# A change to a kernel

A Trainium2 kernel in raw Bass. Each change is traced through the code before it is run; then its result is given, and at the end why.

## The inputs

From the reference program:

~~~python
D_MODEL = 1024
BATCH = 1
SEQ = 512
DEPTH = 1
HEAD_DIM = 64
MOBA_HEADS = 8
MOBA_WIDTH = MOBA_HEADS * HEAD_DIM
MOBA_BLOCK = 256
MOBA_TOPK = 3
MOBA_Q_BLOCK = 64
ALIBI_MAX = 8.0
GLA_HEADS = 4
GLA_DK = 64
GLA_DV = 128
GLA_KEY_WIDTH = GLA_HEADS * GLA_DK
GLA_VAL_WIDTH = GLA_HEADS * GLA_DV
GLA_GATE_RANK = 16
GLA_GATE_TAU = 16.0
GLA_CHUNK = 64
MIX_WIDTH = MOBA_WIDTH + GLA_VAL_WIDTH
PROJ_WIDTH = 3 * MOBA_WIDTH + 2 * GLA_KEY_WIDTH + 2 * GLA_VAL_WIDTH + GLA_GATE_RANK
N_EXPERTS = 32
TOP_K = 4
D_EXPERT = D_MODEL
SWIGLU_ALPHA = 1.702
SWIGLU_LIMIT = 7.0
MOE_ROW_BLOCK = 128
PLE_DIM = 256
EPS = 1e-6
kernel_name = 'hybrid_moba_gla_moe_ple'
_drawn_inputs = setup_inputs
def setup_inputs(seed: int = 0) -> dict:
    key = jax.random.key(seed)
    ks = jax.random.split(key, 19)
    L = DEPTH
    def nrm(k, shape, scale):
        return jax.random.normal(k, shape, jnp.float32) * scale
    return {
        'x': nrm(ks[0], (BATCH, SEQ, D_MODEL), 1.0),
        'p': nrm(ks[1], (DEPTH, BATCH, SEQ, PLE_DIM), 1.0),
        'g_mix': 1.0 + nrm(ks[2], (L, D_MODEL), 0.01),
        'w_in': nrm(ks[3], (L, D_MODEL, PROJ_WIDTH), D_MODEL ** -0.5),
        'w_gla_gate': nrm(ks[4], (L, GLA_GATE_RANK, GLA_KEY_WIDTH), GLA_GATE_RANK ** -0.5),
        'b_gla_gate': nrm(ks[5], (L, GLA_KEY_WIDTH), 0.1),
        'g_gla_norm': 1.0 + nrm(ks[6], (L, GLA_DV), 0.01),
        'w_out': nrm(ks[7], (L, MIX_WIDTH, D_MODEL), MIX_WIDTH ** -0.5),
        'g_ffn': 1.0 + nrm(ks[8], (L, D_MODEL), 0.01),
        'w_router': nrm(ks[9], (L, D_MODEL, N_EXPERTS), D_MODEL ** -0.5),
        'b_router': nrm(ks[10], (L, N_EXPERTS), 0.01),
        'w1': nrm(ks[11], (L, N_EXPERTS, D_MODEL, 2 * D_EXPERT), D_MODEL ** -0.5),
        'b1': nrm(ks[12], (L, N_EXPERTS, 2 * D_EXPERT), 0.01),
        'w2': nrm(ks[13], (L, N_EXPERTS, D_EXPERT, D_MODEL), D_EXPERT ** -0.5),
        'b2': nrm(ks[14], (L, N_EXPERTS, D_MODEL), 0.01),
        'w_ple_gate': nrm(ks[15], (L, D_MODEL, D_MODEL), D_MODEL ** -0.5),
        'w_ple_proj': nrm(ks[16], (L, PLE_DIM, D_MODEL), PLE_DIM ** -0.5),
        'g_ple': 1.0 + nrm(ks[17], (L, D_MODEL), 0.01),
        'g_final': 1.0 + nrm(ks[18], (D_MODEL,), 0.01),
    }
def setup_inputs(seed=0):
    import zlib
    import numpy as np
    out = dict(_drawn_inputs(seed))
    spreads = {}
    factors = {'g_gla_norm': 12.562,
     'b1': 25.215,
     'b2': 96.544,
     'g_ple': 200.0,
     'g_final': 199.029,
     'g_mix': 2.981,
     'g_ffn': 11.529,
     'b_router': 13.264}
    for name, (base, spread) in spreads.items():
        noise = np.random.default_rng([zlib.crc32(name.encode()), seed]).standard_normal(out[name].shape)
        drawn = base * np.exp(spread * noise) if base else spread * noise
        out[name] = __import__('jax').numpy.asarray(drawn.astype(out[name].dtype))
    for name, factor in factors.items():
        out[name] = (out[name] * factor).astype(out[name].dtype)
    return out
~~~

## The kernel

This version passes the check below. Parts that the changes do not touch are left out, as marked.

~~~python
from contextlib import ExitStack
import concourse.bass as bass
from concourse import mybir
F32 = mybir.dt.float32
# ... lines 5 to 10 stand in the diff
P = 128
SEQ = 512
D = 1024
NT = SEQ // P
NC = D // P
HD = 64
MH = 8
GH = 4
GC = 64
RANK = 16
TAU = 16.0
NE = 32
TOPK = 4
CAP = 96
NEXTRA = SEQ * TOPK // CAP
NBLK = NE + NEXTRA
NTAB = NBLK + 1
MAXFULL = (SEQ - 1) // CAP
LIMIT = 7.0
ALPHA = 1.702
# ... lines 31 to 36 stand in the diff
                 w1, b1, w2, b2, w_ple_gate, w_ple_proj, g_ple, g_final, out):
    ctx = ExitStack()
    with ctx:
        def sb(name, shape, dt=F32):
            return ctx.enter_context(nc.sbuf_tensor(name, shape, dt))
        def sem(name):
            return ctx.enter_context(nc.semaphore(name))
# ... lines 44 to 46 left out
        W = sb("W", [P, 24576])
        w1q = W[:, 0:16384].rearrange("p (q c n) -> p q c n", q=4, c=NC)
        w2h = W[:, 16384:24576].rearrange("p (f n) -> p f n", f=NC)
        def in_w(at, *shape):
# ... lines 51 to 54 left out
            return v.rearrange("p (a b) -> p a b", a=shape[0]) if len(shape) == 2 else v
        aT = in_w(0, NC, SEQ)
        qT = in_w(4096, 4, SEQ)
        kT = in_w(6144, 4, SEQ)
        xs = in_w(4096, NT, D)
# ... lines 60 to 67 stand in the diff
        kraw = in_w(19456, 2, SEQ)
        G = in_w(20480, 2, SEQ)
# ... lines 70 to 73 left out
        yg = in_w(0, 16, D)
        ple_in = in_w(16384, NT, D)
# ... lines 76 to 129 stand in the diff
        rsg = sb("rsg", [P, GH])
        nmax = sb("nmax", [P, NT * MH])
# ... lines 132 to 136 left out
        idxf = sb("idxf", [P, NT, TOPK])
        ex4 = sb("ex4", [P, NT, TOPK])
# ... lines 139 to 145 stand in the diff
        xbase = sb("xbase", [P, NE])
        Bs = sb("Bs", [P, NT * TOPK])
        Js = sb("Js", [P, NT * TOPK])
# ... lines 149 to 158 stand in the diff
        small_in = sem("small_in")
        bias_in = sem("bias_in")
        wst_in = [sem("wst_in0"), sem("wst_in1")]
# ... lines 162 to 168 stand in the diff
        dve_step = sem("dve_step")
        turned = sem("turned")
        turned_out = sem("turned_out")
        x_rstd = sem("x_rstd")
        ms_ready = sem("ms_ready")
        rstd_ready = sem("rstd_ready")
# ... lines 175 to 237 left out
        ple_stored = sem("ple_stored")
        blocks_done = sem("blocks_done")
        xg_in = sem("xg_in")
        zero_ready = sem("zero_ready")
# ... lines 242 to 253 stand in the diff
        tail_in = sem("tail_in")
        h2_ready = sem("h2_ready")
# ... lines 256 to 270 left out
        NGRP = 37
        slope = [2.0 ** (-8.0 * (h + 1) / MH) for h in range(MH)]
# ... lines 273 to 285 stand in the diff
            n = eng.value_load(tab[0:1, NEXTRA:NEXTRA + 1], min_val=0, max_val=NEXTRA)
            with eng.If(n > 0):
                with eng.Fori(0, n) as i:
                    body(i)
            return n
        block = ctx.enter_context(nc.Block())
        @block.sync
        def _(sp):
            for t in range(NT):
                sp.dma_start(H[:, t], x[0, t * P:(t + 1) * P, :]).then_inc(x_in[t], 16)
            sp.dma_start(vraw[0:8, :], g_mix[0].rearrange("(c p) -> c p", p=P)).then_inc(vec_in, 16)
            sp.dma_start(vraw[8:16, :], g_ffn[0].rearrange("(c p) -> c p", p=P)).then_inc(vec_in, 16)
            sp.dma_start(vraw[16:18, :], b_gla_gate[0].rearrange("(c p) -> c p", p=P)).then_inc(vec_in, 16)
            sp.dma_start(vraw[18:19, :], g_gla_norm).then_inc(vec_in, 16)
# ... lines 300 to 307 stand in the diff
            sp.wait_ge(zero_ready, 1)
            sp.dma_start(y_rows[NE * CAP:, :].rearrange("(i r) n -> r i n", r=CAP), zero.unsqueeze(1).to_broadcast([CAP, NEXTRA, D])).then_inc(y_zeroed, 16)
            wo_v = w_out[0].rearrange("(c p) n -> p c n", p=P)
            for n in range(2):
                sp.wait_ge(proj, GRP[CH[4 + n][0]] + 4)
                sp.dma_start(wst[:, n], wo_v[:, :, n * 512:(n + 1) * 512]).then_inc(wst_in[n], 16)
            sp.wait_ge(tg_done, NT)
            sp.wait_ge(on_ready, NT)
            load_expert(sp, 0, 0, False)
# ... lines 317 to 326 stand in the diff
            def body(i):
# ... lines 328 to 334 stand in the diff
                sp.wait_ge(o_ready, t + 1)
                sp.dma_start(out[0, t * P:(t + 1) * P, :], OUTB[:, t % 2]).then_inc(o_stored[t % 2], 16)
            for i in range(2):
                sp.wait_ge(o_stored[i], 16 * (NT // 2))
        @block.gpsimd
        def _(pool):
# ... lines 341 to 346 left out
            def const(ins):
                consts_made[0] += 1
                ins.then_inc(consts, 1)
                pool.wait_ge(consts, consts_made[0])
            pool.dma_start(wgate[:], w_gla_gate[0]).then_inc(small_in, 16)
            pool.dma_start(wr[:], w_router[0].rearrange("(c p) n -> p c n", p=P)).then_inc(small_in, 16)
            pool.dma_start(brow[:], b_router).then_inc(small_in, 16)
            link(pool.memset(ident[:], 0.0))
# ... lines 355 to 360 stand in the diff
            link(pool.memset(keep, 1.0))
            const(pool.memset(keep[:, 0:SEQ:GC], 0.0))
            link(pool.iota(dist[:, 0:512], [[0, GH], [1, P]], base=1, channel_multiplier=-1, allow_small_or_imprecise_dtypes=True))
            link(pool.tensor_scalar(dist[:, 0:512], dist[:, 0:512], 0.0, None, ALU.max))
            link(pool.tensor_scalar(dist[:, 0:512], dist[:, 0:512], 1.0, None, ALU.min))
# ... lines 366 to 368 left out
            for t in range(NT):
                n = (t + 1) * P
                dt_ = dist[:, dbase[t]:dbase[t] + n]
                link(pool.iota(dt_, [[1, n]], base=-t * P, channel_multiplier=-1, allow_small_or_imprecise_dtypes=True))
                const(pool.affine_select(out=dt_, in_=dt_, compare_op=ALU.is_ge, fill=MASKED * 256.0, base=t * P,
                                   pattern=[[-1, n]], channel_multiplier=1))
# ... lines 375 to 384 stand in the diff
            const(pool.memset(st[:, 0], 0.0))
            const(pool.memset(AT, 0.0))
            pool.memset(zero, 0.0).then_inc(zero_ready, 1)
            def go_rstd(t):
                pool.wait_ge(go_ss, t + 1)
                pool.tensor_tensor(rsg[:], ssg[:], mhalf[:, 0:GH], ALU.pow).then_inc(go_rs, 1)
            def h_rstd(t):
                pool.wait_ge(h_ms, t + 1)
                pool.tensor_tensor(rstd[:, 4:5], ss[:, 4:5], mhalf[:, 0:1], ALU.pow).then_inc(h_rs, 1)
# ... lines 394 to 400 left out
            pool.dma_start(gple, g_ple[0].partition_broadcast(P)).then_inc(gple_in, 16)
            for t in range(NT):
                pool.wait_ge(pp_ss, t + 1)
                link(pool.tensor_scalar(ss[:, 5:6], ss[:, 7:8], 1.0 / D, EPS, ALU.mult, ALU.add))
                pool.tensor_tensor(rstd[:, 5:6], ss[:, 5:6], mhalf[:, 0:1], ALU.pow).then_inc(pp_rs, 1)
# ... lines 406 to 408 left out
                pool.tensor_tensor(pleo[:, t], pleo[:, t], gple, ALU.mult).then_inc(ple_ready, 1)
            def gather(b):
                if b > 0:
                    pool.wait_ge(xt_done, b)
                pool.indirect_dma_start(XG, None, f_rows, bass.IndirectOffsetOnAxis(ap=tokix[:, b:b + 1].bitcast(U32), axis=0)).then_inc(xg_in, 16)
# ... lines 414 to 421 left out
            for t in range(NT):
                for k in range(TOPK):
                    s = t * TOPK + k
                    pool.indirect_dma_start(yg[:, s], None, y_rows, bass.IndirectOffsetOnAxis(ap=sloti[:, s:s + 1].bitcast(U32), axis=0)).then_inc(yg_in[t], 16)
            for t in range(NT):
                pool.wait_ge(h3_ms, t + 1)
                pool.tensor_tensor(rstd[:, 6:7], ss[:, 6:7], mhalf[:, 0:1], ALU.pow).then_inc(h3_rs, 1)
        @block.scalar
        def _(act):
            for t in range(NT):
                act.wait_ge(x_in[t], 16)
                act.activation(xs[:, t], H[:, t], ACT.Square, accum_out=ss[:, t:t + 1]).then_inc(ms_ready, 1)
            act.wait_ge(turned_out, 1)
            for g in range(NC):
                act.wait_ge(proj, g + 1)
                act.activation(aT[:, g], ps[:, g % 4], ACT.Copy, scale=vc[:, g:g + 1]).then_inc(proj_out, 1)
            def evac(g, dst, scale=1.0):
                act.wait_ge(proj, g + 1)
                act.activation(dst, ps[0:dst.shape[0], g % 4], ACT.Copy, scale=scale).then_inc(proj_out, 1)
# ... lines 441 to 470 left out
            for t in range(NT):
# ... lines 472 to 477 left out
                act.activation(rg[:, t], ps[:, g % 4], ACT.Copy).then_inc(sig_r, 1)
# ... lines 479 to 484 left out
            def pt_copy(u):
# ... lines 486 to 489 left out
                act.activation(PTs[:, u % 2, 0:n], ps[:, 6 + u % 2, 0:n], ACT.Copy).then_inc(pt_out, 1)
            def h_square(t):
# ... lines 492 to 497 left out
                act.activation(F, H[:, t], ACT.Square, accum_out=ss[:, 4:5]).then_inc(h_ss, 1)
            def store_f(t):
                act.wait_ge(f_ready, t + 1)
                act.dma_start(f_rows[t * P:(t + 1) * P, :], F).then_inc(f_stored, 16)
            for t in range(NT):
# ... lines 503 to 512 left out
                act.activation(ON, ps[:, 1], ACT.Square).then_inc(go_sq, 1)
                act.wait_ge(tm_done, t + 1)
                act.activation(actT[:, 0:4, t * P:(t + 1) * P], ps[:, 2].rearrange("p (c q) -> p c q", c=4), ACT.Copy).then_inc(tm_out, 1)
# ... lines 516 to 522 left out
            act.wait_ge(wo_done, 2 * NT)
            act.dma_start(wpp, w_ple_proj[0].rearrange("(c p) n -> p c n", p=P)).then_inc(ple_ld, 16)
# ... lines 525 to 530 stand in the diff
            for t in range(NT):
                a = 2 * (t % 2)
                pl = ps[:, a:a + 2].rearrange("p a n -> p (a n)")
                act.wait_ge(pp_done, t + 1)
# ... lines 535 to 559 stand in the diff
            def tail_norm(t):
                act.wait_ge(h3_ready, t + 1)
                if t >= 2:
                    act.wait_ge(o_stored[t % 2], 16 * (t // 2))
                act.activation(OUTB[:, t % 2], H[:, t], ACT.Square, accum_out=ssg[:, t:t + 1]).then_inc(h3_ss, 1)
            for t in range(NT):
                for i in range(2):
                    act.wait_ge(h2t_done, 2 * t + i + 1)
                    act.activation(actT[:, 4 * i:4 * i + 4, t * P:(t + 1) * P], ps[:, i].rearrange("p (c q) -> p c q", c=4),
                                   ACT.Copy).then_inc(h2t_out, 1)
# ... lines 570 to 575 left out
                act.activation(SG[:, t % 2], ps[:, a:a + 2].rearrange("p a n -> p (a n)"), ACT.Sigmoid).then_inc(gm_sig, 1)
            tail_norm(NT - 1)
        @block.tensor
        def _(pe):
            pe.wait_ge(consts, 1)
            pe.wait_ge(vec_in, 80)
            pe.transpose(ps[:, 7, 0:19], vraw, ident[0:19, 0:19]).then_inc(turned, 1)
            for c in range(NC):
                if c >= 4:
                    pe.wait_ge(proj_out, c - 3)
                for t in range(NT):
                    if c == 0:
# ... lines 588 to 601 stand in the diff
                    last = pe.matmul(dst, l, r, start=(i == 0), stop=(i == len(pairs) - 1))
                last.then_inc(inc, 1)
            pe.wait_ge(small_in, 48)
            pe.wait_ge(proj_out, NC)
            group(GRP_AG, ps[0:RANK, GRP_AG % 4], [(wag[:, c, :], aT[:, c]) for c in range(NC)])
# ... lines 607 to 610 left out
            for i, (name, _) in enumerate(CH):
                if name == "v":
                    pe.wait_ge(kt_ready, 2)
                    for hp in range(2):
                        g = GRP["ktok"] + hp
                        pe.wait_ge(proj_out, g - 3)
                        for t in range(NT):
# ... lines 618 to 624 stand in the diff
                        for h in range(GH):
                            lo = 64 * (h % 2)
                            last = pe.matmul(ps[lo:lo + 64, bank, at + (h // 2) * P:at + (h // 2 + 1) * P],
# ... lines 628 to 630 left out
                pe.wait_ge(wst_in[i % 2], 16 * (i // 2 + 1))
# ... lines 632 to 638 left out
            def mix_out(t, n, c):
                if c == 0:
                    pe.wait_ge(wst_in[n], 64)
# ... lines 642 to 650 left out
            def ffn_in(t):
# ... lines 652 to 663 left out
                pe.matmul(ps[:, 3, 0:NE], ones[0:1, :], brow[:], start=False, stop=True).then_inc(lg_done, 1)
            pe.wait_ge(proj_out, NGRP)
            pe.wait_ge(gla_kq, 6)
            pe.wait_ge(consts, 17)
# ... lines 668 to 757 left out
            for a in range(NT * TOPK):
                last = pe.matmul(ps[0:CAP, 4, 0:NTAB], ohJ[:, a, :], ohB[:, a, :], start=(a == 0), stop=(a == NT * TOPK - 1))
            last.then_inc(tok_done, 1)
            def turn_x(b):
                pe.wait_ge(xg_in, b * 16 + 16)
# ... lines 763 to 807 stand in the diff
                pe.wait_ge(h2_ready, t + 1)
                for i in range(2):
                    if t >= 1:
                        pe.wait_ge(h2t_out, 2 * t - 1 + i)
                    for c in range(4):
                        last = pe.transpose(ps[:, i, c * P:(c + 1) * P], H[:, t, (4 * i + c) * P:(4 * i + c + 1) * P], ident[:])
                    last.then_inc(h2t_done, 1)
                pe.wait_ge(h2t_out, 2 * t + 2)
                if t >= 2:
# ... lines 817 to 823 stand in the diff
        def _(dve):
# ... lines 825 to 829 left out
            def mean(i, src):
                return dve.tensor_scalar(ss[:, i:i + 1], src, 1.0 / D, EPS, ALU.mult, ALU.add)
            dve.wait_ge(turned, 1)
            dve.tensor_copy(vc[:], ps[:, 7, 0:19]).then_inc(turned_out, 1)
            dve.wait_ge(ms_ready, NT)
            dve.tensor_scalar(ss[:, 0:NT], ss[:, 0:NT], 1.0 / D, EPS, ALU.mult, ALU.add).then_inc(x_rstd, 1)
# ... lines 836 to 844 stand in the diff
            link(dve.tensor_tensor(G, G, tmpG, ALU.subtract))
            dve.wait_ge(consts, 4)
            for hp in range(2):
                dve.tensor_tensor_scan(G[:, hp], keep, G[:, hp], 0.0, ALU.mult, ALU.add).then_inc(g_ready, 1)
            dve.wait_ge(g_ready, 2)
            for hp in range(2):
                gv = G[:, hp].rearrange("p (c s) -> p c s", s=GC)
                dve.tensor_tensor(ktail[:, hp].rearrange("p (c s) -> p c s", s=GC), gv[:, :, GC - 1:GC].to_broadcast([P, 8, GC]), gv,
                                  ALU.subtract).then_inc(dg_ready, 1)
            dve.wait_ge(proj_out, GRP["qk_g"] + 4)
            dve.wait_ge(eg_ready, 1)
            for h in range(GH):
                lo = 64 * (h % 2)
                dve.tensor_tensor(qz[lo:lo + 64, h], qraw[lo:lo + 64, h // 2], eG[lo:lo + 64, h // 2], ALU.mult).then_inc(gla_kq, 1)
            dve.wait_ge(eg_neg, 1)
            for hp in range(2):
                dve.tensor_tensor(kd[:, hp], kraw[:, hp], tmpG[:, hp], ALU.mult).then_inc(gla_kq, 1)
            dve.wait_ge(dg_exp, 1)
            for hp in range(2):
                dve.tensor_tensor(ktail[:, hp], ktail[:, hp], kraw[:, hp], ALU.mult).then_inc(kt_ready, 1)
            dve.wait_ge(consts, 16)
            dve.wait_ge(kv_done, 7)
            for c in range(7):
                bank, at = 4 + c % 2 + 2 * (c // 4), 256 * ((c // 2) % 2)
                if c >= 1:
                    dve.wait_ge(st_ready, 2 * c)
                for hp in range(2):
                    dve.scalar_tensor_tensor(out=st[:, c + 1, hp], in0=st[:, c, hp], scalar=eG[:, hp, c * GC + GC - 1:c * GC + GC],
                                             in1=ps[:, bank, at + hp * P:at + (hp + 1) * P], op0=ALU.mult, op1=ALU.add).then_inc(st_ready, 1)
            for t in range(NT):
                dve.wait_ge(proj_out, GRP["r"] + t + 1)
                dve.wait_ge(sig_r, t + 1)
                dve.tensor_tensor(rg[:, t], rg[:, t], tmpG[:, 0], ALU.mult).then_inc(rg_ready, 1)
            def add_mix(t, n):
                dve.wait_ge(wo_done, 2 * t + n + 1)
                dve.tensor_tensor(H[:, t, n * 512:(n + 1) * 512], H[:, t, n * 512:(n + 1) * 512], ps[:, 3], ALU.add).then_inc(h_ready, 1)
            def ffn_rows(t):
                dve.wait_ge(h_ss, t + 1)
                mean(4, ss[:, 4:5]).then_inc(h_ms, 1)
                dve.wait_ge(h_rs, t + 1)
                dve.tensor_scalar(F, H[:, t], rstd[:, 4:5], None, ALU.mult).then_inc(f_ready, 1)
            def ffn_turned(t):
                for i in range(2):
                    dve.wait_ge(ft_done, 2 * t + i + 1)
                    dve.tensor_tensor(actT[:, 4 * i:4 * i + 4, t * P:(t + 1) * P], ps[:, i].rearrange("p (c q) -> p c q", c=4),
                                      vc[:, 8 + 4 * i:12 + 4 * i].unsqueeze(2).to_broadcast([P, 4, P]), ALU.mult).then_inc(ft_out, 1)
# ... lines 891 to 895 left out
            dve.wait_ge(consts, 17)
# ... lines 897 to 941 left out
            dve.tensor_reduce(Mk[:], oh.rearrange("p (t k) e -> p t e k", k=TOPK), AX.X, ALU.add).then_inc(mk_ready, 1)
            dve.tensor_tensor(ex4[:], top8[:, :, 0:TOPK], top8[:, :, 0:1].to_broadcast([P, NT, TOPK]), ALU.subtract).then_inc(e_in, 1)
# ... lines 944 to 984 left out
            link(dve.tensor_copy(tabf[:, NEXTRA:NEXTRA + 1], xend[0:1, NE - 1:NE]))
            link(dve.tensor_copy(tab[:], tabf[:]))
            dve.wait_ge(tok_done, 1)
            dve.tensor_copy(tokix[:], ps[0:CAP, 4, 0:NTAB]).then_inc(tab_ready, 1)
# ... lines 989 to 1022 stand in the diff
            def body(i):
                e = dve.value_load(tab[0:1, bass.ds(i, 1)], min_val=0, max_val=NE - 1)
                expert_block(i + NE, e)
            extra_blocks(dve, body)
            def tail(t):
# ... lines 1028 to 1031 left out
                dve.tensor_tensor(H[:, t], H[:, t], SG[:, t % 2], ALU.add).then_inc(h3_ready, 1)
            def last_norm(t):
# ... lines 1034 to 1036 left out
                dve.scalar_tensor_tensor(out=OUTB[:, t % 2], in0=H[:, t], scalar=rstd[:, 6:7], in1=gfin, op0=ALU.mult,
                                         op1=ALU.mult).then_inc(o_ready, 1)
# ... lines 1039 to 1065 left out
    for i, (shape, dtype) in enumerate(_OUTS):
# ... lines 1067 to 1071 left out
~~~

## The check

Each version is built for the chip and then run in the instruction-level simulator with its race detector on. The run must end, and the outputs must be finite and agree with the reference within bounds. A version can fail by a data race, a semaphore race, a deadlock, NaN or inf, wrong values, a read of memory that it has not written, or a refusal by the build. The simulator fills memory that was never written with NaN and refuses most reads of bytes that still belong to an earlier tile.

## Change 1, to the kernel above

~~~diff
--- before.py
+++ after.py
@@ -5,6 +5,7 @@
 I32 = mybir.dt.int32
 U32 = mybir.dt.uint32
 U8 = mybir.dt.uint8
+F32R = mybir.dt.float32r
 ALU = mybir.AluOpType
 ACT = mybir.ActivationFunctionType
 AX = mybir.AxisListType
@@ -31,6 +32,8 @@
 EPS = 1e-6
 MASKED = -1.0e30
 WU = 6
+PIECES = 16
+RING = 4
 SWI = 8
 PLE = 256
 def hybrid_layer(nc, x, p, g_mix, w_in, w_gla_gate, b_gla_gate, g_gla_norm, w_out, g_ffn, w_router, b_router,
@@ -60,8 +63,6 @@
         v_ = in_w(8192, NT, 512)
         vg = in_w(10240, NT, 512)
         rg = in_w(12288, NT, 512)
-        b1raw = W[0:NE, 12288:14336]
-        b2raw = W[0:NE, 14336:15360]
         qz = in_w(14336 + 1024, GH, SEQ)
         kd = in_w(17408, 2, SEQ)
         qraw = in_w(18432, 2, SEQ)
@@ -76,54 +77,17 @@
         gfin = W[:, 20480:21504]
         H = sb("H", [P, NT, D])
         actT = sb("actT", [P, NC, SEQ])
-        wst = sb("wst", [P, 2, NC, 512])
-        wpp = wst[:, 0, 0:4, :].rearrange("p a b -> p (a b)").rearrange("p (c n) -> p c n", c=2)
-        prow = wst[:, 0, 4:6, :].rearrange("p a b -> p (a b)").rearrange("p (t n) -> p t n", t=NT)
-        pT = wst[:, 0, 6:8, :]
-        pleo = wst[:, 1, :, :].rearrange("p a b -> p (a b)").rearrange("p (t n) -> p t n", t=NT)
-        M = sb("M", [P, 7680])
-        Pm = M[:, 0:2048].rearrange("p (b n) -> p b n", b=4)
-        PTs = M[:, 2048:3072].rearrange("p (b n) -> p b n", b=2)
-        AT = M[:, 3072:3584]
-        OMS = M[:, 3584:4096]
-        ON = M[:, 4096:4608]
-        st = M[:, 4608:6656].rearrange("p (c h n) -> p c h n", c=8, h=2)
-        F = M[:, 6656:7680]
-        gple = M[:, 6656:7680]
-        zero = M[0:CAP, 6656:7680]
-        oh = M[:, 0:512].rearrange("p (a e) -> p a e", e=NE)
-        prod = M[:, 512:1024].rearrange("p (a e) -> p a e", e=NE)
-        ohJ = M[:, 1024:2560].rearrange("p (a j) -> p a j", j=CAP)
-        ohB = M[:, 2560:2560 + 16 * NTAB].rearrange("p (a b) -> p a b", b=NTAB)
-        XT = M[:, 3456:4224].rearrange("p (c j) -> p c j", c=NC)
-        XG = M[0:CAP, 4608:5632]
-        HID = M[:, 0:768].rearrange("p (f j) -> p f j", f=NC)
-        T1 = M[:, 768:1152].rearrange("p (f j) -> p f j", f=4)
-        T2 = M[:, 1152:1536].rearrange("p (f j) -> p f j", f=4)
-        SIG = M[:, 1536:1920].rearrange("p (f j) -> p f j", f=4)
-        YT = M[:, 1920:2688].rearrange("p (m j) -> p m j", m=NC)
-        YR = M[0:CAP, 5632:6656]
-        SG = M[:, 0:2048].rearrange("p (b n) -> p b n", b=2)
-        OUTB = M[:, 2048:4096].rearrange("p (b n) -> p b n", b=2)
+        b12raw = actT[:].rearrange("p c n -> p (c n)")[0:2 * NE, 0:3 * D]
         ident = sb("ident", [P, P])
         before = sb("before", [P, P])
         ones = sb("ones", [P, P])
-        chunk_ok = sb("chunk_ok", [P, GH, P], U8)
-        keep = M[:, 128:640]
-        dist = sb("dist", [P, 1280])
         it_j = sb("it_j", [P, CAP])
         it_b = sb("it_b", [P, NTAB])
         tok = sb("tok", [P, NT])
         mhalf = sb("mhalf", [P, 8])
-        vraw = M[0:19, 0:P]
         vc = sb("vc", [P, 19])
         brow = sb("brow", [1, NE])
-        wag = sb("wag", [P, NC, RANK])
-        wgate = sb("wgate", [RANK, 256])
-        wr = sb("wr", [P, NC, NE])
-        agT = M[0:RANK, 2048:2560]
-        b1T = sb("b1T", [P, NC, 2, NE])
-        b2T = sb("b2T", [P, NC, NE])
+        pair = sb("pair", [2 * NE, NE])
         ss = sb("ss", [P, 8])
         rstd = sb("rstd", [P, 8])
         ssg = sb("ssg", [P, GH])
@@ -139,7 +103,6 @@
         gate = sb("gate", [P, NT, TOPK])
         s4 = sb("s4", [P, NT])
         Mk = sb("Mk", [P, NT, NE])
-        full, has, Jm = (M[:, a:a + NT * NE].rearrange("p (t e) -> p t e", t=NT) for a in (5376, 5504, 5632))
         cnt = sb("cnt", [P, NE])
         extra = sb("extra", [P, NE])
         xend = sb("xend", [P, NE])
@@ -149,10 +112,54 @@
         slotf = sb("slotf", [P, NT * TOPK])
         sloti = sb("sloti", [P, NT * TOPK], I32)
         tokix = sb("tokix", [CAP, NTAB], I32)
-        xcmp = M[0:1, 4608:4608 + NEXTRA * NE].rearrange("p (b e) -> p b e", b=NEXTRA)
         held = sb("held", [1, 1])
         tabf = sb("tabf", [1, NEXTRA + 1])
         tab = sb("tab", [1, NEXTRA + 1], I32)
+        def scope(*shapes):
+            with ExitStack() as held_here:
+                return [held_here.enter_context(nc.sbuf_tensor(name, shape, dt)) for name, shape, dt in shapes]
+        dist, chunk_ok, wag, wgate, wr, AT, OMS, M, wst = scope(
+            ("dist", [P, 1280], F32),
+            ("chunk_ok", [P, GH, P], U8),
+            ("wag", [P, NC, RANK], F32), ("wgate", [RANK, 256], F32), ("wr", [P, NC, NE], F32),
+            ("AT", [P, 512], F32), ("OMS", [P, 512], F32), ("M", [P, 6656], F32),
+            ("wst", [P, 2, NC, 512], F32))
+        AT, OMS = AT[:], OMS[:]
+        wpp = wst[:, 0, 0:4, :].rearrange("p a b -> p (a b)").rearrange("p (c n) -> p c n", c=2)
+        prow = wst[:, 0, 4:6, :].rearrange("p a b -> p (a b)").rearrange("p (t n) -> p t n", t=NT)
+        pT = wst[:, 0, 6:8, :]
+        pleo = wst[:, 1, :, :].rearrange("p a b -> p (a b)").rearrange("p (t n) -> p t n", t=NT)
+        Pm = M[:, 0:2048].rearrange("p (b n) -> p b n", b=4)
+        PTs = M[:, 2048:3072].rearrange("p (b n) -> p b n", b=2)
+        vraw = M[0:19, 0:P]
+        keep = M[:, 128:640]
+        agT = M[0:RANK, 2048:2560]
+        ON = M[:, 3072:3584]
+        st = M[:, 3584:5632].rearrange("p (c h n) -> p c h n", c=8, h=2)
+        F = M[:, 5632:6656]
+        gple = M[:, 5632:6656]
+        zero = M[0:CAP, 5632:6656]
+        oh = M[:, 0:512].rearrange("p (a e) -> p a e", e=NE)
+        prod = M[:, 512:1024].rearrange("p (a e) -> p a e", e=NE)
+        ohJ = M[:, 1024:2560].rearrange("p (a j) -> p a j", j=CAP)
+        ohB = M[:, 2560:2560 + 16 * NTAB].rearrange("p (a b) -> p a b", b=NTAB)
+        xcmp = M[0:1, 3584:3584 + NEXTRA * NE].rearrange("p (b e) -> p b e", b=NEXTRA)
+        full, has, Jm = (M[:, a:a + NT * NE].rearrange("p (t e) -> p t e", t=NT) for a in (4256, 4384, 4512))
+        BB, M2, XTh, XTl, sel, WS = scope(
+            ("BB", [2 * NE, 3 * D], F32R),
+            ("M2", [P, 5376], F32),
+            ("XTh", [P, NC, CAP], F32R), ("XTl", [P, NC, CAP], F32R),
+            ("sel", [2 * NE, CAP], F32R),
+            ("WS", [P, RING, 2, 2, 512], F32R))
+        HIDT = M2[:, 0:768].rearrange("p (f j) -> p f j", f=NC)
+        T1, T2, SIG = M2[0:CAP, 768:1024], M2[0:CAP, 1024:1280], M2[0:CAP, 1280:1536]
+        HIDr = M2[0:CAP, 1536:2560]
+        YR = M2[0:CAP, 2560:3584]
+        XTf = M2[:, 3584:4352].rearrange("p (c j) -> p c j", c=NC)
+        XG = M2[0:CAP, 4352:5376]
+        TL, wpg = scope(("TL", [P, 10080], F32), ("wpg", [P, 2, NC, 512], F32))
+        SG = TL[:, 0:2048].rearrange("p (b n) -> p b n", b=2)
+        OUTB = TL[:, 2048:4096].rearrange("p (b n) -> p b n", b=2)
         ps = ctx.enter_context(nc.psum_tensor("ps", [P, 8, 512], F32))
         x_in = [sem(f"x_in{t}") for t in range(NT)]
         vec_in = sem("vec_in")
@@ -162,7 +169,6 @@
         ple_ld = sem("ple_ld")
         gple_in = sem("gple_in")
         w_in_s = [sem(f"w_unit_in{u}") for u in range(WU)]
-        w_used = sem("w_used")
         consts = sem("consts")
         pool_step = sem("pool_step")
         act_step = sem("act_step")
@@ -242,12 +248,24 @@
         y_zeroed = sem("y_zeroed")
         xt_done = sem("xt_done")
         xt_ready = sem("xt_ready")
+        xh_ready = sem("xh_ready")
+        xl_ready = sem("xl_ready")
+        bb_hi = sem("bb_hi")
+        bb_ready = sem("bb_ready")
+        sel_ready = sem("sel_ready")
+        pair_ready = sem("pair_ready")
+        w_hi = sem("w_hi")
+        w_lo = sem("w_lo")
+        piece_used = sem("piece_used")
+        w2_used = sem("w2_used")
+        h1_done = sem("h1_done")
         moe_step = sem("moe_step")
         glu_min = sem("glu_min")
         sig_done = sem("sig_done")
-        hid_done = sem("hid_done")
-        yt_ready = sem("yt_ready")
-        yr_done = sem("yr_done")
+        hid_ready = sem("hid_ready")
+        th_done = sem("th_done")
+        ht_out = sem("ht_out")
+        y_done = sem("y_done")
         yr_out = sem("yr_out")
         y_stored = sem("y_stored")
         yg_in = [sem(f"yg_in{t}") for t in range(NT)]
@@ -273,13 +291,15 @@
         dbase = [0, 128, 384, 768]
         def load_expert(sp, b, e, guard):
             for u in range(WU):
-                if guard:
-                    sp.wait_ge(w_used, b * WU + (u + 1 - WU))
                 if u < 4:
+                    if guard:
+                        sp.wait_ge(w_lo, b * PIECES + (4 * (u + 1) - PIECES))
                     src = w1[0, bass.ds(e, 1), :, u * 512:(u + 1) * 512].rearrange("o (c p) n -> p (o c) n", p=P)
                     sp.dma_start(w1q[:, u], src).then_inc(w_in_s[u], 16)
                 else:
                     k = u - 4
+                    if guard:
+                        sp.wait_ge(w2_used, b * 2 + (k - 1))
                     src = w2[0, bass.ds(e, 1), k * 512:(k + 1) * 512, :].rearrange("o (c p) n -> p (o c) n", p=P)
                     sp.dma_start(w2h[:, 4 * k:4 * k + 4], src).then_inc(w_in_s[u], 16)
         def extra_blocks(eng, body):
@@ -300,8 +320,6 @@
             sp.dma_start(wag[:], w_in_v[:, :, 3072:3088]).then_inc(vec_in, 16)
             for i in range(2):
                 sp.dma_start(wst[:, i], w_in_v[:, :, CH[i][1]:CH[i][1] + 512]).then_inc(wst_in[i], 16)
-            sp.dma_start(b1raw, b1[0]).then_inc(bias_in, 16)
-            sp.dma_start(b2raw, b2[0]).then_inc(bias_in, 16)
             for i in range(2, 6):
                 sp.wait_ge(proj, GRP[CH[i - 2][0]] + 4)
                 sp.dma_start(wst[:, i % 2], w_in_v[:, :, CH[i][1]:CH[i][1] + 512]).then_inc(wst_in[i % 2], 16)
@@ -317,10 +335,6 @@
             sp.wait_ge(ple_ready, NT)
             for t in range(NT):
                 sp.dma_start(ple_rows[t * P:(t + 1) * P, :], pleo[:, t]).then_inc(ple_stored, 16)
-            sp.wait_ge(ple_stored, 16 * NT)
-            wg_v = w_ple_gate[0].rearrange("(c p) n -> p c n", p=P)
-            for n in range(2):
-                sp.dma_start(wst[:, n], wg_v[:, :, n * 512:(n + 1) * 512]).then_inc(wst_in[n], 16)
             with sp.Fori(1, NE) as b:
                 load_expert(sp, b, b, True)
             sp.wait_ge(tab_ready, 1)
@@ -328,7 +342,11 @@
                 e = sp.value_load(tab[0:1, bass.ds(i, 1)], min_val=0, max_val=NE - 1)
                 load_expert(sp, i + NE, e, True)
             n = extra_blocks(sp, body)
-            sp.wait_ge(w_used, (n + NE) * WU)
+            sp.wait_ge(piece_used, (n + NE) * PIECES)
+            wg_v = w_ple_gate[0].rearrange("(c p) n -> p c n", p=P)
+            for i in range(2):
+                sp.dma_start(wpg[:, i], wg_v[:, :, i * 512:(i + 1) * 512]).then_inc(wst_in[i], 16)
+            sp.wait_ge(w2_used, (n + NE) * 2)
             sp.dma_start(ple_in, ple_rows.rearrange("(t p) n -> p t n", p=P)).then_inc(tail_in, 16)
             sp.dma_start(gfin, g_final.partition_broadcast(P)).then_inc(tail_in, 16)
             for t in range(NT):
@@ -355,6 +373,9 @@
             const(pool.affine_select(out=ident[:], in_=ident[:], compare_op=ALU.not_equal, fill=1.0, base=0,
                                pattern=[[-1, P]], channel_multiplier=1))
             const(pool.memset(mhalf[:], -0.5))
+            pool.wait_ge(x_rstd, 1)
+            pool.tensor_tensor(rstd[:, 0:NT], ss[:, 0:NT], mhalf[:, 0:NT], ALU.pow).then_inc(rstd_ready, 1)
+            pool.wait_ge(rstd_ready, 1)
             link(pool.memset(ones[:], 1.0))
             const(pool.affine_select(out=before[:], in_=ones[:], compare_op=ALU.is_gt, fill=0.0, base=0,
                                pattern=[[1, P]], channel_multiplier=-1))
@@ -375,10 +396,6 @@
             const(pool.iota(it_j[:], [[1, CAP]], base=0, channel_multiplier=0, allow_small_or_imprecise_dtypes=True))
             const(pool.iota(it_b[:], [[1, NTAB]], base=0, channel_multiplier=0, allow_small_or_imprecise_dtypes=True))
             const(pool.iota(tok[:], [[P, NT]], base=0, channel_multiplier=1, allow_small_or_imprecise_dtypes=True))
-            pool.wait_ge(consts, 2)
-            pool.wait_ge(x_rstd, 1)
-            pool.tensor_tensor(rstd[:, 0:NT], ss[:, 0:NT], mhalf[:, 0:NT], ALU.pow).then_inc(rstd_ready, 1)
-            pool.wait_ge(turned_out, 2)
             for h in range(GH):
                 lo = 64 * (1 - h % 2)
                 const(pool.memset(qz[lo:lo + 64, h, :], 0.0))
@@ -525,6 +542,9 @@
             act.dma_start(prow, p[0, 0].rearrange("(t p) n -> p t n", p=P)).then_inc(ple_ld, 16)
             act.wait_ge(e_in, 1)
             act.activation(ex4[:], ex4[:], ACT.Exp).then_inc(e_out, 1)
+            for i in range(2):
+                act.dma_start(b12raw[i * NE:(i + 1) * NE, 0:2 * D], b1[0]).then_inc(bias_in, 16)
+                act.dma_start(b12raw[i * NE:(i + 1) * NE, 2 * D:3 * D], b2[0]).then_inc(bias_in, 16)
             for c in range(2):
                 act.wait_ge(pt2_done, c + 1)
                 act.activation(pT[:, c], ps[:, 4 + c], ACT.Copy).then_inc(pt2_out, 1)
@@ -535,25 +555,65 @@
                 act.activation(pleo[:, t], pl, ACT.Square, accum_out=ss[:, 7:8]).then_inc(pp_ss, 1)
                 act.wait_ge(pp_rs, t + 1)
                 act.activation(pleo[:, t], pl, ACT.Copy, scale=rstd[:, 5:6]).then_inc(pp_out, 1)
-            def sigmoid(b, hf):
-                act.wait_ge(glu_min, b * 2 + (hf + 1))
+            act.wait_ge(bias_in, 64)
+            act.activation(BB[:], b12raw, ACT.Copy).then_inc(bb_hi, 1)
+            def split_hi(b, p, first=False):
+                q, k = p // RING, p % RING
+                if k == 0:
+                    act.wait_ge(w_in_s[q], b * 16 + 16)
+                if not first:
+                    act.wait_ge(piece_used, b * PIECES + (p + 1 - RING))
+                act.activation(WS[:, k, 0], w1q[:, q, 2 * k:2 * k + 2], ACT.Copy).then_inc(w_hi, 1)
+            def split_x(b):
+                act.wait_ge(xt_ready, b * 2 + 2)
+                act.activation(XTh[:], XTf, ACT.Copy).then_inc(xh_ready, 1)
+            def sigmoid(b, q, first):
+                act.wait_ge(glu_min, b * 4 + (q + 1))
+                if q > 0 or not first:
+                    act.wait_ge(hid_ready, b * 4 + q)
                 act.activation(SIG, T1, ACT.Sigmoid, scale=ALPHA).then_inc(sig_done, 1)
-            def store_y(b):
-                act.wait_ge(yr_done, b + 1)
+            def hidden_out(b, g, first):
+                act.wait_ge(th_done, b * 2 + (g + 1))
+                if not first:
+                    act.wait_ge(w2_used, b * 2 + (g - 1))
+                act.activation(HIDT[:, 4 * g:4 * g + 4], ps[:, 6 + g, 0:4 * CAP].rearrange("p (f j) -> p f j", f=4),
+                               ACT.Copy).then_inc(ht_out, 1)
+            def store_y(b, first=False):
+                act.wait_ge(y_done, b + 1)
+                if not first:
+                    act.wait_ge(y_stored, b * 16)
                 for i in range(2):
-                    act.activation(YR[:, i * 512:(i + 1) * 512], ps[0:CAP, 6 + i], ACT.Copy).then_inc(yr_out, 1)
+                    act.activation(YR[:, i * 512:(i + 1) * 512], ps[0:CAP, 4 + i], ACT.Copy).then_inc(yr_out, 1)
                 act.wait_ge(yr_out, b * 2 + 2)
                 act.dma_start(y_rows[bass.ds(b * CAP, CAP), :], YR).then_inc(y_stored, 16)
-            sigmoid(0, 0)
-            sigmoid(0, 1)
-            def body(b):
-                sigmoid(b, 0)
-                store_y(b - 1)
-                sigmoid(b, 1)
-                act.wait_ge(y_stored, b * 16)
-            with act.Fori(1, NE) as b:
-                body(b)
-            n = extra_blocks(act, lambda i: body(i + NE))
+            def expert_block(b, first=False, second=False):
+                if not first:
+                    for p in range(0, 4):
+                        split_hi(b, p)
+                    store_y(b - 1, second)
+                for p in range(4, 8):
+                    split_hi(b, p)
+                sigmoid(b, 0, first)
+                for p in range(8, 12):
+                    split_hi(b, p)
+                sigmoid(b, 1, first)
+                for p in range(12, 16):
+                    split_hi(b, p)
+                sigmoid(b, 2, first)
+                hidden_out(b, 0, first)
+                sigmoid(b, 3, first)
+                act.wait_ge(h1_done, b * 4 + 4)
+                split_x(b + 1)
+                hidden_out(b, 1, first)
+            act.wait_ge(ple_stored, 16 * NT)
+            for k in range(RING):
+                split_hi(0, k, True)
+            split_x(0)
+            expert_block(0, True)
+            expert_block(1, False, True)
+            with act.Fori(2, NE) as b:
+                expert_block(b)
+            n = extra_blocks(act, lambda i: expert_block(i + NE))
             store_y(n + (NE - 1))
             act.wait_ge(y_stored, (n + NE) * 16)
             act.activation(held[:], tok[0:1, 0:1], ACT.Copy).then_inc(blocks_done, 1)
@@ -588,14 +648,6 @@
                         pe.wait_ge(xs_ready, t + 1)
                     last = pe.transpose(ps[:, c % 4, t * P:(t + 1) * P], xs[:, t, c * P:(c + 1) * P], ident[:])
                 last.then_inc(proj, 1)
-            pe.wait_ge(bias_in, 32)
-            for c in range(NC):
-                for s in range(2):
-                    at = (c * 2 + s) * NE
-                    last = pe.transpose(ps[:, 5, at:at + NE], b1raw[:, 2 * c * P + s:2 * (c + 1) * P:2], ident[0:NE, 0:NE])
-            for c in range(NC):
-                last = pe.transpose(ps[:, 6, c * NE:(c + 1) * NE], b2raw[:, c * P:(c + 1) * P], ident[0:NE, 0:NE])
-            last.then_inc(turned, 1)
             def group(g, dst, pairs, inc=proj):
                 pe.wait_ge(proj_out, g - 3)
                 for i, (l, r) in enumerate(pairs):
@@ -618,7 +670,6 @@
                             last = pe.transpose(ps[:, g % 4, t * P:(t + 1) * P], ktail[:, hp, t * P:(t + 1) * P], ident[:])
                         last.then_inc(proj, 1)
                     pe.wait_ge(proj_out, GRP["ktok"] + 2)
-                    pe.wait_ge(turned_out, 3)
                     for c in range(7):
                         t, r = c // 2, GC * (c % 2)
                         bank, at = 4 + c % 2 + 2 * (t // 2), 256 * (t % 2)
@@ -763,45 +814,58 @@
                 for c in range(NC):
                     last = pe.transpose(ps[:, 6 + c // 4, (c % 4) * CAP:(c % 4 + 1) * CAP], XG[:, c * P:(c + 1) * P], ident[0:CAP, 0:CAP])
                 last.then_inc(xt_done, 1)
-            def turn_y(b):
-                pe.wait_ge(yt_ready, b * 2 + 2)
-                for m in range(NC):
-                    last = pe.transpose(ps[0:CAP, 6 + m // 4, (m % 4) * P:(m % 4 + 1) * P], YT[:, m, :], ident[:])
-                last.then_inc(yr_done, 1)
+            def hidden_quarter(b, q, first):
+                for k in range(RING):
+                    pe.wait_ge(w_lo, b * PIECES + (RING * q + k + 1))
+                    if k == 0 and q == 0:
+                        pe.wait_ge(xl_ready, b + 1)
+                    if k == 0 and not first:
+                        pe.wait_ge(hid_ready, b * 4 + (q - 3))
+                    for cc in range(2):
+                        c = 2 * k + cc
+                        pe.matmul(ps[0:CAP, q], XTh[:, c], WS[:, k, 0, cc], start=(c == 0), stop=False)
+                        pe.matmul(ps[0:CAP, q], XTh[:, c], WS[:, k, 1, cc], start=False, stop=False)
+                        last = pe.matmul(ps[0:CAP, q], XTl[:, c], WS[:, k, 0, cc], start=False, stop=False)
+                    last.then_inc(piece_used, 1)
+                if q == 0:
+                    pe.wait_ge(sel_ready, b + 1)
+                    if first:
+                        pe.wait_ge(bb_ready, 1)
+                pe.matmul(ps[0:CAP, q], sel[:], BB[:, q * 512:(q + 1) * 512], start=False, stop=True).then_inc(h1_done, 1)
+            def turn_hidden(b, g):
+                pe.wait_ge(hid_ready, b * 4 + (2 * g + 2))
+                for f in range(4 * g, 4 * g + 4):
+                    last = pe.transpose(ps[:, 6 + g, (f % 4) * CAP:(f % 4 + 1) * CAP], HIDr[:, f * P:(f + 1) * P], ident[0:CAP, 0:CAP])
+                last.then_inc(th_done, 1)
             def expert_block(b, first):
-                pe.wait_ge(xt_ready, b * 2 + 2)
-                for q in range(4):
-                    pe.wait_ge(w_in_s[q], b * 16 + 16)
-                    if not first and q % 2 == 0:
-                        pe.wait_ge(hid_done, b * 2 + (q // 2 - 1))
-                    for jj in range(2):
-                        j = 2 * q + jj
-                        for s in range(2):
-                            for c in range(NC):
-                                last = pe.matmul(ps[:, 2 * (j // 4) + s, (j % 4) * CAP:(j % 4 + 1) * CAP],
-                                                 w1q[:, q, c, 256 * jj + s:256 * (jj + 1):2], XT[:, c], start=(c == 0), stop=(c == NC - 1))
-                    last.then_inc(w_used, 1)
-                    if q == 1 and not first:
-                        turn_y(b - 1)
+                hidden_quarter(b, 0, first)
+                turn_x(b + 1)
+                hidden_quarter(b, 1, first)
+                hidden_quarter(b, 2, first)
+                pe.wait_ge(xt_ready, b * 2 + 4)
+                turn_hidden(b, 0)
+                hidden_quarter(b, 3, first)
                 if not first:
                     pe.wait_ge(yr_out, b * 2)
-                turn_x(b + 1)
                 for f in range(NC):
+                    if f == 3:
+                        turn_hidden(b, 1)
                     if f % 4 == 0:
                         pe.wait_ge(w_in_s[4 + f // 4], b * 16 + 16)
-                        pe.wait_ge(hid_done, b * 2 + (f // 4 + 1))
-                    for m in range(NC):
-                        last = pe.matmul(ps[:, 4 + m // 4, (m % 4) * CAP:(m % 4 + 1) * CAP], w2h[:, f, m * P:(m + 1) * P], HID[:, f],
-                                         start=(f == 0 and m % 4 == 0), stop=(f == NC - 1), skip_group_check=True)
+                        pe.wait_ge(ht_out, b * 2 + (f // 4 + 1))
+                    for n in range(2):
+                        last = pe.matmul(ps[0:CAP, 4 + n], HIDT[:, f], w2h[:, f, n * 512:(n + 1) * 512], start=(f == 0), stop=False)
                     if f % 4 == 3:
-                        last.then_inc(w_used, 1)
+                        last.then_inc(w2_used, 1)
+                for n in range(2):
+                    last = pe.matmul(ps[0:CAP, 4 + n], sel[:], BB[:, 2 * D + n * 512:2 * D + (n + 1) * 512], start=False, stop=True)
+                last.then_inc(y_done, 1)
             pe.wait_ge(pp_out, NT)
             turn_x(0)
             expert_block(0, True)
             with pe.Fori(1, NE) as b:
                 expert_block(b, False)
-            n = extra_blocks(pe, lambda i: expert_block(i + NE, False))
-            turn_y(n + (NE - 1))
+            extra_blocks(pe, lambda i: expert_block(i + NE, False))
             pe.wait_ge(wst_in[0], 80)
             pe.wait_ge(wst_in[1], 80)
             for t in range(NT):
@@ -817,7 +881,7 @@
                     pe.wait_ge(gm_sig, t - 1)
                 for n in range(2):
                     for c in range(NC):
-                        last = pe.matmul(ps[:, 2 + 2 * (t % 2) + n], actT[:, c, t * P:(t + 1) * P], wst[:, n, c],
+                        last = pe.matmul(ps[:, 2 + 2 * (t % 2) + n], actT[:, c, t * P:(t + 1) * P], wpg[:, n, c],
                                          start=(c == 0), stop=(c == NC - 1))
                 last.then_inc(gm_done, 1)
         @block.vector
@@ -836,9 +900,8 @@
             dve.wait_ge(rstd_ready, 1)
             for t in range(NT):
                 dve.tensor_scalar(xs[:, t], H[:, t], rstd[:, t:t + 1], None, ALU.mult).then_inc(xs_ready, 1)
-            dve.wait_ge(turned, 2)
-            dve.tensor_copy(b1T[:].rearrange("p c s e -> p (c s e)"), ps[:, 5]).then_inc(turned_out, 1)
-            dve.tensor_copy(b2T[:].rearrange("p c e -> p (c e)"), ps[:, 6, 0:256]).then_inc(turned_out, 1)
+            dve.wait_ge(consts, 1)
+            dve.tensor_tensor(pair[:], ident[0:2 * NE, 0:NE], ident[0:2 * NE, NE:2 * NE], ALU.add).then_inc(pair_ready, 1)
             dve.wait_ge(gx_ready, 1)
             link(dve.tensor_scalar(G, G, 0.0, None, ALU.min))
             dve.wait_ge(gln, 1)
@@ -989,34 +1052,60 @@
             def turned_x(b):
                 dve.wait_ge(xt_done, b + 1)
                 for i in range(2):
-                    dve.tensor_tensor(XT[:, 4 * i:4 * i + 4], ps[:, 6 + i, 0:4 * CAP].rearrange("p (c j) -> p c j", c=4),
+                    dve.tensor_tensor(XTf[:, 4 * i:4 * i + 4], ps[:, 6 + i, 0:4 * CAP].rearrange("p (c j) -> p c j", c=4),
                                       vc[:, 8 + 4 * i:12 + 4 * i].unsqueeze(2).to_broadcast([P, 4, CAP]), ALU.mult).then_inc(xt_ready, 1)
+            def rest_x(b):
+                dve.wait_ge(xt_ready, b * 2 + 2)
+                dve.wait_ge(xh_ready, b + 1)
+                dve.tensor_tensor(XTl[:], XTf, XTh[:].bitcast(F32), ALU.subtract).then_inc(xl_ready, 1)
+            def split_lo(b, p):
+                q, k = p // RING, p % RING
+                dve.wait_ge(w_hi, b * PIECES + (p + 1))
+                dve.tensor_tensor(WS[:, k, 1], w1q[:, q, 2 * k:2 * k + 2], WS[:, k, 0].bitcast(F32), ALU.subtract).then_inc(w_lo, 1)
+            def choose_bias(e):
+                dve.tensor_tensor(sel[:], pair[:, bass.ds(e, 1)].to_broadcast([2 * NE, CAP]), ones[0:2 * NE, 0:CAP], ALU.mult).then_inc(sel_ready, 1)
+            def swiglu(b, q, first):
+                s0 = 2 * q
+                dve.wait_ge(h1_done, b * 4 + (q + 1))
+                if q > 0 or not first:
+                    dve.wait_ge(hid_ready, b * 4 + q)
+                dve.tensor_scalar(T1, ps[0:CAP, q, 0:512:2], LIMIT, None, ALU.min).then_inc(glu_min, 1)
+                dve.tensor_scalar(T2, ps[0:CAP, q, 1:512:2], LIMIT, -LIMIT, ALU.min, ALU.max).then_inc(moe_step, 1)
+                dve.wait_ge(moe_step, b * SWI + (s0 + 1))
+                dve.wait_ge(glu_min, b * 4 + (q + 1))
+                dve.scalar_tensor_tensor(out=T2, in0=T2, scalar=1.0, in1=T1, op0=ALU.add, op1=ALU.mult).then_inc(moe_step, 1)
+                dve.wait_ge(moe_step, b * SWI + (s0 + 2))
+                dve.wait_ge(sig_done, b * 4 + (q + 1))
+                if not first:
+                    dve.wait_ge(th_done, b * 2 + (q // 2 - 1))
+                dve.tensor_tensor(HIDr[:, q * 256:(q + 1) * 256], T2, SIG, ALU.mult).then_inc(hid_ready, 1)
             def expert_block(b, e, first=False):
-                for hf in range(2):
-                    s0 = 4 * hf
-                    dve.wait_ge(w_used, b * WU + (2 * hf + 2))
-                    bias = [b1T[:, 4 * hf:4 * hf + 4, s, bass.ds(e, 1)].to_broadcast([P, 4, CAP]) for s in range(2)]
-                    hid = [ps[:, 2 * hf + s, 0:4 * CAP].rearrange("p (f j) -> p f j", f=4) for s in range(2)]
-                    if hf == 1 or not first:
-                        dve.wait_ge(hid_done, b * 2 + hf)
-                    dve.tensor_tensor(T1, hid[0], bias[0], ALU.add).then_inc(moe_step, 1)
-                    dve.tensor_tensor(T2, hid[1], bias[1], ALU.add).then_inc(moe_step, 1)
-                    dve.wait_ge(moe_step, b * SWI + (s0 + 1))
-                    dve.tensor_scalar(T1, T1, LIMIT, None, ALU.min).then_inc(glu_min, 1)
-                    dve.wait_ge(moe_step, b * SWI + (s0 + 2))
-                    dve.tensor_scalar(T2, T2, LIMIT, -LIMIT, ALU.min, ALU.max).then_inc(moe_step, 1)
-                    dve.wait_ge(moe_step, b * SWI + (s0 + 3))
-                    dve.wait_ge(glu_min, b * 2 + (hf + 1))
-                    dve.scalar_tensor_tensor(out=T2, in0=T2, scalar=1.0, in1=T1, op0=ALU.add, op1=ALU.mult).then_inc(moe_step, 1)
-                    dve.wait_ge(moe_step, b * SWI + (s0 + 4))
-                    dve.wait_ge(sig_done, b * 2 + (hf + 1))
-                    dve.tensor_tensor(HID[:, 4 * hf:4 * hf + 4], T2, SIG, ALU.mult).then_inc(hid_done, 1)
+                if not first:
+                    for p in range(0, 4):
+                        split_lo(b, p)
+                    dve.wait_ge(y_done, b)
+                    choose_bias(e)
+                dve.wait_ge(xl_ready, b + 1)
                 turned_x(b + 1)
-                dve.wait_ge(w_used, b * WU + WU)
-                for i in range(2):
-                    dve.tensor_tensor(YT[:, 4 * i:4 * i + 4], ps[:, 4 + i, 0:4 * CAP].rearrange("p (m j) -> p m j", m=4),
-                                      b2T[:, 4 * i:4 * i + 4, bass.ds(e, 1)].to_broadcast([P, 4, CAP]), ALU.add).then_inc(yt_ready, 1)
+                for p in range(4, 8):
+                    split_lo(b, p)
+                swiglu(b, 0, first)
+                for p in range(8, 12):
+                    split_lo(b, p)
+                swiglu(b, 1, first)
+                for p in range(12, 16):
+                    split_lo(b, p)
+                swiglu(b, 2, first)
+                swiglu(b, 3, first)
+                rest_x(b + 1)
+            dve.wait_ge(bb_hi, 1)
+            dve.tensor_tensor(BB[NE:2 * NE, :], b12raw[NE:2 * NE, :], BB[NE:2 * NE, :].bitcast(F32), ALU.subtract).then_inc(bb_ready, 1)
+            for k in range(RING):
+                split_lo(0, k)
+            dve.wait_ge(pair_ready, 1)
+            choose_bias(0)
             turned_x(0)
+            rest_x(0)
             expert_block(0, 0, True)
             with dve.Fori(1, NE) as b:
                 expert_block(b, b)
~~~

### Trace

1. Hunks in order.
- Adds `F32R`, `PIECES = 16`, `RING = 4`; drops `b1raw`, `b2raw`, `b1T`, `b2T`, `w_used`.
- Adds `b12raw` (a view of `actT`, [64, 3072]) and `pair`.
- Three `scope` calls reuse one SBUF range: A (`dist`, `chunk_ok`, `wag`, `wgate`, `wr`, `AT`, `OMS`, `M`, `wst`), B (`BB`, `M2`, `XTh`, `XTl`, `sel`, `WS`), C (`TL`, `wpg`).
- New semaphores `w_hi`, `w_lo`, `piece_used`, `w2_used`, `h1_done` and others.
- SP: new `load_expert` guards; the gate weights go to `wpg` after the blocks.
- Pool: `rstd` moves early; `turned_out` 2 wait removed.
- ACT: `b12raw` loads, `BB` copy, new expert block.
- PE: bias transposes removed; banks 0-3 hold hidden quarters, 4-5 y, 6-7 transposes.
- DVE: `pair`, low parts, `swiglu`.

2. Byte map per partition, measured from the common base and ignoring padding.
- A: `dist` 0-5120, `chunk_ok` to 5632, `wag` to 6144, `wgate` to 7168, `wr` to 8192, `AT` to 10240, `OMS` to 12288, `M` 12288-38912, `wst` 38912-71680.
- B: `BB` 0-12288, `M2` 12288-33792, `XTh` to 36864, `XTl` to 39936, `sel` to 40320, `WS` 40320-73088.
- C: `TL` 0-40320, `wpg` 40320-73088, exactly on `WS`.
- Inside `M`: `oh` 12288, `ohJ` 16384-22528, `ohB` to 25984, `xcmp` 26624-29312, `full/has/Jm` 29312-30848, `F/gple/zero` 34816-38912.
- Inside `M2`: `HIDT` 12288-15360, `T1/T2/SIG` to 18432, `HIDr` to 22528, `YR` to 26624, `XTf` 26624-29696, `XG` 29696-33792.
- Space: the old `wst`, `M`, `dist`, `chunk_ok`, `wag`, `wgate`, `wr`, `b1T`, `b2T` sum to 74752 bytes. The new need is 73088 plus 128 for `pair`, so the total shrinks.

3. Are `WS`, `XTh`, `XTl`, `sel` written over live `wst`/`gple`? `act.wait_ge(ple_stored, 16 * NT)` precedes the first `split_hi` and `split_x(0)`. The stores follow `ple_ready` NT, which follows Pool's last `gple` read and the PLE matmuls on `wpp` and `pT`. DVE's `split_lo(0,k)` waits `w_hi`, and `choose_bias(0)` and `rest_x(0)` come after it, so they inherit that order. `XG` and `XTf` over `full/has/xcmp` follow the gather, whose first waits are left out.

4. `BB` over `dist`..`OMS`, including `wr`. ACT waits `e_in`, which DVE raises after top-8 of all tiles, so the router reads of `wr` and the attention reads are behind it. The first `split_hi(0,0)` waits `w_in_s[0]` 16 from the unguarded load. Closed as far as printed.

5. `b12raw` loads land in `actT`. Last earlier readers are PE's `mix_out` (`wo_done` 2·NT, waited on by ACT) and `ffn_in` (before `e_in`). The four DMAs share `bias_in`, waited only at the full 64. The next `actT` writer is ACT in the tail, long after `bb_ready`. One remaining question: do `qT`/`kT` or other `W` views matter? No, `W` is only freed of `b1raw` and `b2raw`.

6. Ring counts, PE against ACT and DVE.
- `split_hi(b,p)` waits `piece_used ≥ 16b+p−3`: for b=0, p=4 this is 1, the end of slot 0's six matmuls. For b=1, p=0 it is 13, piece 12 of block 0, slot 0. That also covers `WS[:,k,1]`, since `split_lo` waits `w_hi`.
- PE waits `w_lo ≥ 16b+4q+k+1`, matching one increment per piece.
- SP guard for unit u: `w_lo ≥ 16(b−1)+4(u+1)`; b=1, u=0 gives 4, after both readers of `w1q[:,0]`. For `w2h`: `w2_used ≥ 2b+k−1`, 1 and 2 at b=1.
- `wpg` loads after `piece_used` reaches the final count; `wst_in` totals 16+16+16+16+16 = 80 as PE expects.

7. Can the block cycle lock? ACT b=1: `split_hi(1,0..3)` need PE quarter 3 of block 0, which sits after `turn_hidden(0,0)`. That needs `hid_ready` 2 and `xt_ready` 4, both produced earlier on DVE. ACT's `hidden_out(0,1)` waits `th_done` 2; PE issues it at f=3, needing `hid_ready` 4, which needs `sigmoid(0,3)`, earlier on ACT. PE at f=0 needs `ht_out` 1, from `hidden_out(0,0)`, before `sigmoid(0,3)`. DVE `y_done ≥ b` follows `split_lo(b,0..3)`, which need ACT past `hidden_out(b−1,1)`; PE reaches `y_done` without more DVE work. `turned_x(b+1)` needs `turn_x(b+1)`, after quarter 0, which needs `sel_ready`, earlier. No cycle appears.

8. PSUM banks 6/7. `turn_x(b+1)` writes both after quarter 0 of b. The previous readers are `hidden_out(b−1,g)`, which PE waited on through `ht_out` at f=0 and f=4. `turn_hidden(b,0)` follows `xt_ready ≥ 2b+4`, the end of DVE's reads. Banks 0-3: `hid_ready ≥ 4b+q−3` closes DVE's reads of bank q in block b−1. Banks 4/5: `yr_out ≥ 2b`. For block 0, bank 4 was read by the `tokix` copy on DVE, which precedes `split_lo`, and banks 0-3 follow `pp_out` NT. The groups in banks 4 and 5 each take their own `start`.

9. SBUF reuse in the block.
- `XTf`: `turned_x(b+1)` waits `xl_ready ≥ b+1`, after `rest_x(b)`, itself after `xh_ready`.
- `XTh`: `h1_done ≥ 4b+4` precedes `split_x(b+1)`; `XTl` inherits it through `xh_ready`.
- `sel`: `y_done ≥ b`. `HIDT`: `w2_used ≥ 2b+g−1`. `HIDr`: `th_done ≥ 2b+q//2−1`. `YR`: `y_stored ≥ 16b`, one store in flight.
- `T1/T2/SIG`: `hid_ready ≥ 4b+q` on both engines; `moe_step` gives 2 per quarter, 8 = `SWI`.
- First block: `HIDr`, `YR` overlay `ohJ/ohB`, read by PE before `tok_done`, so earlier than `h1_done`; `HIDT`, `T1` overlay `oh` and `prod`, read by DVE before its block work.

10. Removed waits. `pool.wait_ge(turned_out, 2)` stood before the `qz` memsets. `qz` begins at 15360, past both raw bias views, so it guarded nothing in `qz`. `st` (26624-34816) and `AT` are untouched by early data. `pe.wait_ge(turned_out, 3)` guarded banks 5/6 for the removed copies only. Moved `rstd` reads `mhalf` after `const` waited. `consts` counts are unchanged.

11. Values and operands. `pair[r,e]` is 1 at r=e and r=e+32, so `sel` picks high row plus low row of `BB`; rows 32-63 hold raw minus high. Both inputs of that subtraction start at partition 32; both inputs of `pair` start at 0. Columns `0:512:2` and `1:512:2` give glu and linear, with bias added before the clamps as before. Three products per chunk drop only low×low. Every F32R operand is written by ACT or DVE under its F32R name before PE reads it; no HWDGE DMA targets F32R. Matmul outputs are 96×512, one bank. The Trainium skill, PSUM page, notes that float32r matmuls force the full column group yet clear only written quadrants, here 0-95, which suffices. On further build limits for float32r the Trainium skill does not say.

12. Tail. `SG`, `OUTB` (0-16384) overlay `BB`, `HIDT`, `T1`; their writes follow `gm_done`, after all PE block work. `ple_in` waits the final `w2_used`. `yg` over `w1q` follows `blocks_done` in lines left out.

13. Weighing. No certain fault appears in the printed lines. The riskiest new access is the first `WS` write over `pleo` and `pT`, closed by `act.wait_ge(ple_stored, 16 * NT)`. Residual risk lies in build rules for float32r and in the overlaid scopes at places left out. The forecast is a pass.

Verdict before the run: it passes the check (chance of passing: 66 in 100).

### Result

The version passed the check.

## Why change 1 passed

A near version failed with a data race:

~~~text
RaceCondition: Serialization hazard (Pool instruction with Q7 core 4 writing SBUF partitions 64-79 then Pool instruction with Q7 core 0 writing SBUF partitions 64-79): the earlier instruction is Pool instruction #35 and engine Pool is only synchronized with Pool instructions through #34 when the current instruction issues; two Q7 cores both reading, or both writing, the same 16 SBUF partitions at the same time can corrupt data and hang the Pool engine (seen on trn2 hardware). Make the Pool engine wait for the earlier instruction's completion before it issues the current one.
Earlier instruction:
[cut]
~~~

From that version to this one:

~~~diff
--- before.py
+++ after.py
@@ -374,4 +374,7 @@
                                pattern=[[-1, P]], channel_multiplier=1))
             const(pool.memset(mhalf[:], -0.5))
+            pool.wait_ge(x_rstd, 1)
+            pool.tensor_tensor(rstd[:, 0:NT], ss[:, 0:NT], mhalf[:, 0:NT], ALU.pow).then_inc(rstd_ready, 1)
+            pool.wait_ge(rstd_ready, 1)
             link(pool.memset(ones[:], 1.0))
             const(pool.affine_select(out=before[:], in_=ones[:], compare_op=ALU.is_gt, fill=0.0, base=0,
@@ -394,7 +397,4 @@
             const(pool.iota(it_b[:], [[1, NTAB]], base=0, channel_multiplier=0, allow_small_or_imprecise_dtypes=True))
             const(pool.iota(tok[:], [[P, NT]], base=0, channel_multiplier=1, allow_small_or_imprecise_dtypes=True))
-            pool.wait_ge(consts, 2)
-            pool.wait_ge(x_rstd, 1)
-            pool.tensor_tensor(rstd[:, 0:NT], ss[:, 0:NT], mhalf[:, 0:NT], ALU.pow).then_inc(rstd_ready, 1)
             for h in range(GH):
                 lo = 64 * (1 - h % 2)
~~~

The fragile place is the Pool queue just before `const(pool.memset(qz[lo:lo + 64, h, :], 0.0))`. The change removes `pool.wait_ge(turned_out, 2)`. In the original order that wait stood between the `rstd` `tensor_tensor` and the memset. It also ordered Pool behind its own write: `turned_out` 2 came from DVE's `b1T` copy, issued after `dve.wait_ge(rstd_ready, 1)`.

The near version dropped the wait and left `rstd` in place. That write starts at partition 0, so core 4 writes partitions 64-79. The h=0 memset has `lo` = 64, so core 0 writes partitions 64-79. These are the cores and partitions in the message. The message cuts the instructions, but the diff moves only the `rstd` write and its waits, and that write is the one Pool instruction not waited on before the memset, which fits "only synchronized with Pool instructions through #34".

The rule comes from the message: two Q7 cores may not write the same 16 partitions at once, even in different tensors. The Trainium skill, GPSIMD Engine Reference, agrees that consecutive Pool instructions are no barrier between cores.

This version moves the write early and follows it with `pool.wait_ge(rstd_ready, 1)`. The memset now follows `const(pool.iota(tok[:], ...))`, which waits on `consts`. A chip was not run.

The trace in hindsight. The trace reached the pass without seeing the nearest risk. Step 10 tested the removed `turned_out` 2 wait only against the bytes of `qz`, `st` and `AT`, missed that it also ordered Pool's `rstd` write before the memsets, and never cited `pool.wait_ge(rstd_ready, 1)`. Steps 6 to 9 hold on recount and closed the block ring. Steps 3 and 12 rested on left-out lines (first gather waits, `blocks_done`); step 4's order from `e_in` to the router and attention reads also runs through left-out lines. The result settles the float32r build doubt and, for the simulator, the overlaid scopes.

To carry over. When a wait is removed from the Pool queue, check whether it also ordered the Pool instruction before it against the one after it, not only the bytes it guarded. Two Pool writes whose different start partitions put two Q7 cores on the same 16 partitions need a completion wait or an explicit drain between them, even into different tensors.
